# A change to a kernel

A Trainium2 kernel in raw Bass. Each change is traced through the code before it is run; then its result is given, and at the end why.

## The inputs

From the reference program:

~~~python
D_MODEL = 1024
BATCH = 1
SEQ = 1024
DEPTH = 2
DEC_BATCH = 1
DEC_SEQ = 64
PAST_LEN = 256
CHUNK = 64
HEAD_DIM = 64
D_MIX = D_MODEL
RMS_EPS = 1e-6
NEG_INF = -1e30
N_EVEN = (DEPTH + 1) // 2
N_ODD = DEPTH // 2
H_A = (D_MIX // 2) // HEAD_DIM
KVH_A = 2
G_A = H_A // KVH_A
WINDOW = 128
A_LEFT = WINDOW // CHUNK
A_KEEP = min(WINDOW, PAST_LEN)
T5_BUCKETS = 32
T5_MAX_DIST = 128
C_B = D_MIX // 2
H_B = C_B // HEAD_DIM
DECAY_LORA = 64
ICLR_LORA = 64
VRES_LORA = 32
GATE_LORA = 128
LNX_EPS = 64e-5
B_SPLITS = (C_B, DECAY_LORA, C_B, C_B, ICLR_LORA, GATE_LORA)
B_PROJ = sum(B_SPLITS)
H_C = (D_MIX // 2) // HEAD_DIM
C_LEFT = 8
C_KEEP = min(C_LEFT * CHUNK, PAST_LEN)
REL_CLIP = 128
C_D = D_MIX // 2
CONV_W = 31
LN_EPS = 1e-5
D_FF = -(-8 * D_MODEL // (3 * 256)) * 256
E_SPLITS = (H_A * HEAD_DIM, KVH_A * HEAD_DIM, KVH_A * HEAD_DIM, B_PROJ)
O_SPLITS = (H_C * HEAD_DIM, H_C * HEAD_DIM, H_C * HEAD_DIM, 2 * C_D)
E_IN = sum(E_SPLITS)
O_IN = sum(O_SPLITS)
~~~

The reference program's inputs, by name, type and shape:

~~~text
x_prompt: float32 [1, 1024, 1024]
x_sample: float32 [1, 64, 1024]
cache_a_k: float32 [1, 1, 128, 2, 64]
cache_a_v: float32 [1, 1, 128, 2, 64]
state_b_wkv: float32 [1, 1, 8, 64, 64]
state_b_shift: float32 [1, 1, 1792]
cache_c_k: float32 [1, 1, 256, 8, 64]
cache_c_v: float32 [1, 1, 256, 8, 64]
state_d_conv: float32 [1, 1, 30, 512]
norm_mix_g: float32 [2, 1024]
norm_ffn_g: float32 [2, 1024]
norm_final_g: float32 [1024]
t5_table: float32 [32, 8]
w_in_e: float32 [1, 1024, 2560]
w_out_e: float32 [1, 1024, 1024]
a_sink: float32 [1, 8]
b_mu: float32 [1, 1792]
b_w0: float32 [1, 512]
b_w2: float32 [1, 64, 512]
b_a0: float32 [1, 512]
b_a2: float32 [1, 64, 512]
b_g2: float32 [1, 128, 512]
b_kk: float32 [1, 512]
b_ka: float32 [1, 512]
b_rk: float32 [1, 8, 64]
b_lnx_w: float32 [1, 512]
b_lnx_b: float32 [1, 512]
b_v0: float32 [0, 512]
b_v1: float32 [0, 512, 32]
b_v2: float32 [0, 32, 512]
w_in_o: float32 [1, 1024, 2560]
w_out_o: float32 [1, 1024, 1024]
c_rel_table: float32 [1, 8, 257]
d_dw_w: float32 [1, 31, 512]
d_dw_b: float32 [1, 512]
d_ln_g: float32 [1, 512]
d_ln_b: float32 [1, 512]
ffn_w_gate: float32 [2, 1024, 2816]
ffn_w_up: float32 [2, 1024, 2816]
ffn_w_down: float32 [2, 2816, 1024]
~~~

## The kernel

This version passes the check below. Parts that the changes do not touch are left out, as marked.

~~~python
from contextlib import ExitStack
import numpy as np
import concourse.bass as bass
from concourse import mybir
F32 = mybir.dt.float32
F32R = mybir.dt.float32r
ACT = mybir.ActivationFunctionType
ALU = mybir.AluOpType
AX = mybir.AxisListType.X
ds = bass.ds
P = 128
D = 1024
KT = D // P
SEQ = 1024
DEC = 64
NT = SEQ + DEC
CHUNK = 64
HD = 64
PAIRS = 4
GROUPS = [(0, 384), (384, 384), (768, 320)]
NG = len(GROUPS)
# ... lines 22 to 30 left out
BLOCKS = 9
WAVE = 3
SLOTS = 3
TURN_LAG, VALUE_LAG = 2, 3
TAPS_CONV, TAPS_ATT = 5, 6
# ... lines 36 to 44 left out
UW = 2 * (TAPS - 1) + NT
ZW = UW - (TAPS - 1)
VEC_A, VEC_C = 384, 768
def repeat(eng, start, end, body):
    if end - start <= 1:
        for i in range(start, end):
            body(i)
    else:
        with eng.Fori(start, end) as i:
            body(i)
class Chain:
# ... lines 56 to 65 left out
    def loop(self, start, end, per, body):
        if end - start <= 1:
            for i in range(start, end):
                body(i)
            return
        first = self.n
        with self.eng.Fori(start, end) as i:
            self.extra = (i - start) * per
            body(i)
        assert self.n - first == per, (self.n - first, per)
        self.extra = 0
        self.n = first + per * (end - start)
def trunk(nc, d):
    ctx = ExitStack()
    with ctx:
        def at(name, shape, offset, dt=F32):
            return nc.alloc_sbuf_tensor_at(name, shape, dt, offset=offset, align_bytes=4)
# ... lines 83 to 92 left out
        h_hi = at("h_hi", [P, KT, NT], H0, F32R)
        h_lo = at("h_lo", [P, KT, NT], H0 + KT * tok, F32R)
        sumsq = at("sumsq", [P, NT], TMP0)
        rstd = at("rstd", [P, NT], TMP0 + tok)
        o = TMP0 + 2 * tok
        gate_t = at("gate_t", [P, NG, 384], o)
        up_t = at("up_t", [P, 2, 384], o + 4608)
        hid_t = at("hid_t", [P, 2, 384], o + 7680)
        shift_t = at("shift_t", [P, 2, W1], o)
        sq_t = gate_t
        x = at("x", [P, KT, NT], BIG0)
        hid0 = BIG0 + 8 * 4 * PBW
        hid_hi = at("hid_hi", [P, HID, NT], hid0, F32R)
        hid_lo = at("hid_lo", [P, HID, NT], hid0 + HID * tok, F32R)
        pb = at("pb", [P, NPB, PBW], BIG0)
        akvq = at("akvq", [P, 6, NT], BIG0 + NPB * 4 * PBW)
        cproj = at("cproj", [P, 12, NT], BIG0)
        u_buf = at("u_buf", [P, 4, UW], BIG0 + 12 * tok)
        z_buf = at("z_buf", [P, 4, NT], BIG0 + 12 * tok + 16 * UW)
        w_raw = [at(f"w_raw{s}", [P, KT, P], WR0 + s * 4 * D) for s in range(2)]
        w_hi = [at(f"w_hi{s}", [P, KT, P], WR0 + (2 + s) * 4 * D, F32R) for s in range(2)]
        w_lo = [at(f"w_lo{s}", [P, KT, P], WR0 + (4 + s) * 4 * D, F32R) for s in range(2)]
# ... lines 115 to 117 left out
        def const(name, shape):
            t = at(name, shape, cursor[0])
            cursor[0] += 4 * int(np.prod(shape[1:]))
            return t
        ident = const("ident", [P, P])
# ... lines 123 to 138 left out
        zc = at("zc", [P, ZW], zc0)
        vec_sb = const("vec_sb", [P, VEC_A + VEC_C])
# ... lines 141 to 154 left out
        y_mid = at("y_mid", [P, W1], sa0)
        y_var = at("y_var", [P, W1], sa0 + 4 * W1)
# ... lines 157 to 159 left out
        akv = [const("akv0", [P, 2, WAVE, HD]), at("akv1", [P, 2, WAVE, HD], zc0)]
        sa += [at("sa1", [P, 2, WAVE, 6, CHUNK], spare0)]
        tm1 = spare0 + 4 * 2 * WAVE * 6 * CHUNK
        tm += [[at(f"tm1{b}", [P, 4, P], tm1 + 16 * P * b if b < 2 else zc0 + 24 * HD) for b in range(WAVE)]]
        assert tm1 + 2 * 16 * P <= spare_end and 6 * HD + 4 * P <= VEC_A + VEC_C
# ... lines 165 to 170 left out
        bk_hat = const("bk_hat", [P, 2, WAVE * P])
        decay_end = const("decay_end", [P, 2 * BLOCKS])
        wa2 = const("wa2", [P, PAIRS * P])
        g2 = const("g2", [P, PAIRS * P])
        centre = const("centre", [P, P])
        state_in = const("state_in", [P, PAIRS, HD])
        state_out = const("state_out", [P, 2, PAIRS, HD])
        assert cursor[0] <= BIG0 , (cursor[0], BIG0)
        def attention_memory(tag, nb, heads, cache_blocks, v_width, heads_k, pt_blocks, vt_slots):
            cursor[0] = H0
            cols = nb * P + heads
            m = {}
            for name, shape in [("s", [P, SLOTS, 2, cols]), ("bias", [P, 8, cols]), ("vt", [P, vt_slots, BLOCKS, P]),
                                ("k_cache", [P, heads_k, cache_blocks * P]), ("v_cache", [P, cache_blocks, v_width]),
                                ("pt", [P, 2, pt_blocks, P]), ("diag", [P, SLOTS, 2, P]),
                                ("stat", [P, SLOTS, 3, 2])]:
                m[name] = const(f"{tag}_{name}", shape)
            assert cursor[0] <= BIG0, (cursor[0], BIG0)
# ... lines 189 to 194 stand in the diff
        cursor[0] = hid0
        pick_a = const("pick_a", [P, VEC_A])
        pick_c = const("pick_c", [P, 3, VEC_C])
        table_a = const("table_a", [P, 8])
        table_c = const("table_c", [P, 3, 8])
        sq_first = const("sq_first", [P, KT, NT])
        assert cursor[0] <= WR0, (cursor[0], WR0)
        PS = ctx.enter_context(nc.psum_tensor("PS", [P, 8, 512], F32))
        x_home = nc.dram_tensor("x_home", (P, KT, NT), F32, kind="Internal").ap()
        vec_rows = [nc.dram_tensor(f"vec_rows{i}", (8, P, n), F32, kind="Internal") for i, n in enumerate((VEC_A, VEC_C))]
        names = """first_sums first_squares gains_loaded consts_loaded w_loaded0 w_loaded1 w_hi_ready w_lo_ready product_done evac_done
            h_hi_ready h_lo_ready sq_done sum_done stat_done stat_read ms_ready rstd_ready gate_ready
            u_ready hid_ready hid_hi_ready hid_lo_ready dve_chain barrier stored x_saved y_ready
            vec_done vec_copied vec_stored
            rw_loaded squashed low_done sg_ready cum_ready exp_ready ksq_ready
            kks_ready ss_done log_ready root_ready affine_ready ymid_ready rk_ready bonus_done hat_ready tm_done tm_ready ab_done sa_ready
            x_init bt_ready y_done ysb_ready xprod_done xadd akv_done akv_ready wz_done wz_ready reff_done
            r_ready mh_done mdiag_ready hbd_ready mbd_ready s_init s_done s_new yb_done y_stored mean_done
            yc_ready var_done vroot_ready zg_done gated state_ready
            cache_loaded mask_ready u_edge cstate_loaded lnm_done z_ready lnc_ready lnv_done lnr_ready lnq_ready lnz_ready silu_ready""".split()
        sm = {n: sem(n) for n in names}
        at_names = "zero_col vtr_done vt_ready sc_done max_ready exp_done inv_ready diag_ready pt_done pt_ev pv_done o_ev"
        at_sems = [{n: sem(f"{tag}_{n}") for n in at_names.split()} for tag in "ac"]
        bias_loaded = [sem(f"bias_loaded{m}") for m in range(PAIRS)]
# ... lines 219 to 230 left out
        S_IN = [0, 2 + 2 * len(FFN_GROUPS)]
        def stage_groups(layer):
            first = S_IN[layer] + 2
            return [(first + 2 * i, first + 2 * i + 1, k0, kn) for i, (k0, kn) in enumerate(FFN_GROUPS)]
# ... lines 235 to 239 left out
        def pe_tile(pe, n, slot, kn, hi, lo, before=None):
# ... lines 241 to 255 left out
        def pe_stage(pe, s, hi, lo, before=None, norm=None):
# ... lines 257 to 269 left out
        def pe_first(pe):
# ... lines 271 to 280 left out
            for bank, c0, cn in ((6, 0, 512), (7, 512, VEC_C - 512)):
# ... lines 282 to 306 left out
        def sp_tile(sp, s, slot, i):
            name, _, kn, first = stages[s]
# ... lines 309 to 311 left out
            src = d[name][i + first, :, :, :] if not name.startswith("w_d") else d[name][i, :, first:first + kn, :]
            sp.dma_start(w_raw[slot][:, 0:kn, :], src).then_inc(w_loaded[slot], 16)
# ... lines 314 to 375 left out
        def dve_h(dve, norm, h, order, first):
            for n, (i, g) in enumerate(order):
                c0, cn = GROUPS[g]
                dve.wait_ge(sm["h_hi_ready"], first + (n + 1))
# ... lines 380 to 397 left out
        def act_first(act):
            def part(g, first, end):
                act_h(act, 0, 0, [(i, g) for i in range(first, end)])
# ... lines 401 to 428 left out
        def act_rstd(act, norm):
# ... lines 430 to 432 left out
            for g, (c0, cn) in enumerate(GROUPS):
                act.wait_ge(sm["ms_ready"], norm * NG + g + 1)
                act.activation(rstd[:, c0:c0 + cn], rstd[:, c0:c0 + cn], ACT.Exp, scale=-0.5)\
# ... lines 436 to 451 left out
        def dve_in_even(dve, chain):
            dve_rstd(dve, 0)
            for n, (bank, to, cn) in enumerate(((7, 0, VEC_A), (6, VEC_A, 512), (7, VEC_A + 512, VEC_C - 512))):
                dve.wait_ge(sm["vec_done"], n + 1)
                dve.tensor_scalar(vec_sb[0:8, to:to + cn], PS[0:8, bank, 0:cn], HD ** 0.5, None, ALU.mult)\
# ... lines 457 to 477 left out
                for t in range(NPB * i // 6, NPB * (i + 1) // 6):
                    if t >= 2:
                        chain.wait(shifted[t - 2])
                    chain(dve.tensor_tensor(shift_t[:, t % 2, :], pb[:, t, 0:W1], pb[:, t, 1:PBW], ALU.subtract))
                    ins = dve.scalar_tensor_tensor(pb[:, t, 1:PBW], shift_t[:, t % 2, :], mu[:, t:t + 1],
                                                   pb[:, t, 1:PBW], ALU.mult, ALU.add)
                    shifted.append(chain.step(ins))
            chain.wait(shifted[-1])
        def dve_in_odd(dve, taps):
            s = S_IN[1]
            dve_rstd(dve, 2)
            dve_first_rstd(dve, 2)
            dve.memset(u_buf[:, :, 0:TAPS - 1], 0.0).then_inc(sm["u_edge"], 1)
            for i in range(20):
                n = i + bases[s]
                if i >= 8:
                    if i == 8:
# ... lines 495 to 501 stand in the diff
                    if j:
                        dve.wait_ge(sm["u_ready"], j * NG)
                    for g, (c0, cn) in enumerate(GROUPS):
                        dve_scaled(dve, n, 0, g, gate_t[:, g, 0:cn])
                    taps(TAPS_CONV, j)
                    continue
                for g, (c0, cn) in enumerate(GROUPS):
                    if g == 2:
                        dve.wait_ge(sm["u_ready"], j * NG + 1)
                    dve_scaled(dve, n, 1, g, up_t[:, g % 2, 0:cn])
                    dve.wait_ge(sm["evac_done"], n * NG + g + 1)
                    dve.wait_ge(sm["gate_ready"], j * NG + (FT * NG + g + 1))
                    if g < NG - 1:
                        dve.tensor_tensor(u_buf[:, j, TAPS - 1 + c0:TAPS - 1 + c0 + cn],
                                          up_t[:, g % 2, 0:cn], gate_t[:, g, 0:cn], ALU.mult)\
                           .then_inc(sm["u_ready"], 1)
                    else:
                        dve.tensor_tensor(u_buf[:, j, TAPS - 1 + c0:TAPS - 1 + SEQ],
                                          up_t[:, g % 2, 0:PC], gate_t[:, g, 0:PC], ALU.mult)
                        dve.tensor_tensor(u_buf[:, j, 2 * (TAPS - 1) + SEQ:UW],
                                          up_t[:, g % 2, PC:cn], gate_t[:, g, PC:cn], ALU.mult)\
                           .then_inc(sm["u_ready"], 1)
                dve.wait_ge(sm["u_ready"], j * NG + NG)
                taps(TAPS_CONV, j + 1)
# ... lines 526 to 535 left out
        def dve_hidden(dve, s, layer, k0, kn):
            def tile(j):
# ... lines 538 to 543 left out
                for g, (c0, cn) in enumerate(GROUPS):
                    if g == 2:
                        dve.wait_ge(sm["hid_ready"], j * NG + (v0 + 1))
                    dve_scaled(dve, n + 1, 1, g, up_t[:, g % 2, 0:cn])
# ... lines 548 to 551 left out
                    dve.tensor_tensor(hid_t[:, g % 2, 0:cn], up_t[:, g % 2, 0:cn], gate_t[:, g, 0:cn],
# ... lines 553 to 555 left out
        def act_hidden(act, s, layer, k0, kn):
            gate = act_gate(act, ACT.Silu, bases[s])
            def work(j, slot):
# ... lines 559 to 561 left out
                for g, (c0, cn) in enumerate(GROUPS):
                    act.wait_ge(sm["hid_ready"], j * NG + (NG * (layer * FT + k0) + g + 1))
                    act.activation(hid_hi[:, ds(j, 1), c0:c0 + cn], hid_t[:, g % 2, 0:cn], ACT.Copy)\
                       .then_inc(sm["hid_hi_ready"], 1)
            act_stage(act, s, work)
        def pool_hidden(pool, s, layer, k0, kn):
            def work(j, slot):
                if not slot:
                    return
                for g, (c0, cn) in enumerate(GROUPS):
                    pool.wait_ge(sm["hid_hi_ready"], j * NG + (NG * (layer * FT + k0) + g + 1))
                    pool.tensor_tensor(hid_lo[:, ds(j, 1), c0:c0 + cn], hid_t[:, g % 2, 0:cn],
# ... lines 574 to 576 left out
        def dve_residual(dve, s, after=None):
# ... lines 578 to 587 left out
        def concat_source(layer, i, g):
# ... lines 589 to 594 left out
            t = z_buf[:, i - 4, :] if i >= 4 else akvq[:, 2 + i, :] if layer == 0 else cproj[:, 8 + i, :]
            return [((c0, c0 + cn), t[:, c0:c0 + cn])]
        def act_concat(act, layer):
            for i, g in by_group:
                for (a, b), src in concat_source(layer, i, g):
                    ins = act.activation(h_hi[:, i, a:b], src, ACT.Copy)
                ins.then_inc(sm["h_hi_ready"], 1)
        def dve_concat(dve, layer, first):
            for n, (i, g) in enumerate(by_group):
                dve.wait_ge(sm["h_hi_ready"], first + n + 1)
                for (a, b), src in concat_source(layer, i, g):
                    ins = dve.tensor_tensor(h_lo[:, i, a:b], src, h_hi[:, i, a:b].bitcast(F32), ALU.subtract)
# ... lines 607 to 629 left out
        def rwkv_act(act):
# ... lines 631 to 641 left out
            def decay_gate(p):
# ... lines 643 to 645 left out
                act.activation(thirds(at_rt[:, 0, 0:W1]), PS[:, 0:3, 0:G3], ACT.Sigmoid, bias=rw_par[:, p, 0:1])\
                   .then_inc(sm["sg_ready"], 1)
            def rate_gate(p):
# ... lines 649 to 651 left out
                act.activation(thirds(bonus[:, 0:W1]), PS[:, 0:3, 0:G3], ACT.Sigmoid, bias=rw_par[:, p, 1:2])\
                   .then_inc(sm["sg_ready"], 1)
            def norm_log(p):
                act.wait_ge(sm["ss_done"], p + 1)
                act.activation(thirds(kk_[:, 0:W1]), PS[:, 0:3, 0:G3], ACT.Ln, bias=rw_eps[:, 0:1])\
                   .then_inc(sm["log_ready"], 1)
                act.wait_ge(sm["sg_ready"], 2 * p + 2)
                act.activation(kh[:, 0:W1], bonus[:, 0:W1], ACT.Identity, scale=rw_par[:, p, 3:4],
                               bias=rw_par[:, p, 7:8]).then_inc(sm["affine_ready"], 1)
# ... lines 661 to 665 left out
            def main(p, f):
                if p is not None:
                    act.wait_ge(sm["log_ready"], 2 * p if p else 1)
                    act.activation(kk_[:, 0:W1], kk_[:, 0:W1], ACT.Exp, scale=-0.5).then_inc(sm["root_ready"], 1)
                    act.wait_ge(sm["cum_ready"], p + 1)
                    act.activation(pinv[:, 0:W1], kt_[:, 0:W1], ACT.Exp, scale=DECAY).then_inc(sm["exp_ready"], 1)
                    act.activation(at_rt[:, 0, 0:W1], at_rt[:, 0, 0:W1], ACT.Exp, scale=-DECAY)\
# ... lines 673 to 676 left out
                if p is not None:
                    act.activation(at_rt[:, 1, 0:W1], kt_[:, 0:W1], ACT.Exp, scale=-DECAY).then_inc(sm["exp_ready"], 1)
                if f is not None:
                    act.wait_ge(sm["var_done"], f + 1)
                    act.activation(thirds(y_var), PS[:, 0:3, 0:G3], ACT.Ln, scale=1.0 / HD, bias=rw_eps[:, 1:2])\
                       .then_inc(sm["log_ready"], 1)
                    act.wait_ge(sm["log_ready"], 2 * f + 3 if p is not None else 2 * PAIRS)
                    act.activation(y_var[:, :], y_var[:, :], ACT.Exp, scale=-0.5).then_inc(sm["vroot_ready"], 1)
# ... lines 685 to 739 left out
        def rwkv_pe(pe):
# ... lines 741 to 743 left out
            def spread(lhs, rows, rhs, bank):
                for g in range(3):
                    last = pe.matmul(PS[:, bank + g, 0:G3], lhs, rhs[rows, g * G3:(g + 1) * G3],
# ... lines 747 to 781 left out
            def token_major(m, w, b):
# ... lines 783 to 785 left out
                for i in range(4):
                    last = pe.transpose(PS[:, TM_BANKS[b], i * P:(i + 1) * P], sources[i], ident[:, :])
# ... lines 788 to 876 left out
            def inside(w, q):
                s, t = sa[w % 2], tm[w % 2]
                for b in range(WAVE):
                    to = slice(b * CHUNK, (b + 1) * CHUNK)
                    for p, h in quads:
                        pe.matmul(PS[halves[h], 6 + p, to], t[b][halves[p], 3, halves[h]], s[halves[p], h, b, 3, :],
                                  start=b == 0, stop=False, skip_group_check=True)
                    for p, h in quads:
                        pe.matmul(PS[halves[h], 6 + p, to], wz[halves[p], h, b, 1, :], s[halves[p], h, b, 1, :],
# ... lines 886 to 963 left out
        def rwkv_dve(dve, chain):
# ... lines 965 to 969 left out
            dve.scalar_tensor_tensor(centre[:, :], head_ones[:, :], -1.0 / HD, ident[:, :], ALU.mult, ALU.add)
# ... lines 971 to 978 left out
            def scan(p, first, count):
                if first == 0:
                    dve.wait_ge(sm["sg_ready"], 2 * p + 1)
                for c in range(first, min(first + count, NC)):
# ... lines 983 to 1031 left out
            def hats(w):
                for blk, n, c0 in wave_runs(w):
                    ends = decay_end[:, 2 * (WAVE * w + blk):2 * (WAVE * w + blk + n)]
                    for i, src in enumerate((bt_, kt_)):
                        ins = dve.tensor_tensor(
                            bk_hat[:, i, blk * P:(blk + n) * P].rearrange("p (a c) -> p a c", c=CHUNK),
                            src[:, c0:c0 + n * P].rearrange("p (a c) -> p a c", c=CHUNK),
                            ends.unsqueeze(2).broadcast_to([P, 2 * n, CHUNK]), ALU.mult)
                ins.then_inc(sm["hat_ready"], 1)
            def phase(m, back, front):
# ... lines 1042 to 1055 left out
                def new_state(c):
                    dve.wait_ge(sm["s_done"], 17 * m + (6 * back + c + 1))
                    to = 2 * WAVE if back == 2 and c == 3 else c + 1
                    dve.tensor_tensor(s_all[:, to, :], PS[:, 4, 0:HD], h_all[:, c, :], ALU.add)\
# ... lines 1060 to 1119 left out
                        bt_mask(l + 1)
                    if back is not None and 2 * l < steps:
                        new_state(2 * l)
                    for h in range(2):
                        dve.wait_ge(sm["xprod_done"], 10 * qf + (2 * l + h + 1))
                        products = slice(WAVE * CHUNK, 2 * WAVE * CHUNK)
                        if l < LEVELS - 2:
                            dst = xx[:, h, :, :, :].rearrange("p a b c -> p a (b c)")
                            ins = dve.tensor_tensor(dst, PS[:, 2 * h:2 * h + 2, products], dst, ALU.add)
                        else:
                            dst = xx[:, h, 1, :, :].rearrange("p b c -> p (b c)")
                            ins = dve.tensor_tensor(dst, PS[:, 2 * h + 1, products], dst, ALU.add)
                        ins.then_inc(sm["xadd"], 1)
                    if back is not None and 2 * l + 1 < steps:
                        new_state(2 * l + 1)
                    if l == 3 and front < 2:
                        dve.wait_ge(sm["tm_done"], 3 * qf + 3)
                        hats(front + 1)
# ... lines 1138 to 1144 stand in the diff
                return P, n, 0, n * P
            return DEC, 0, cfg["cache"], cfg["cache"] * P + DEC
        def key_blocks(cfg, b):
            rows, own, cached, width = shape_of(cfg, b)
            if own:
                return [(h, i, P) for h in range(2) for i in range(own)]
            return [(h, i, P) for h in range(2) for i in range(cached)] + [(h, cached, DEC) for h in range(2)]
        def turns_through(cfg, n):
            return sum((len(key_blocks(cfg, i % BLOCKS)) + 3) // 4 for i in range(n))
        def each_step(*parts):
            for t in range(STEPS + max(lag for _, lag in parts)):
                for part, lag in parts:
                    if 0 <= t - lag < STEPS:
                        part(t - lag)
        def att_pe(pe, cfg):
            mem, nb, se = cfg["mem"], cfg["nb"], cfg["sems"]
            if cfg["sink"]:
                for bank in range(4):
                    pe.matmul(PS[:, bank, nb * P:nb * P + 1], ident[:, :], x0_mask[:, 0:1], start=True, stop=True)
            def scores(n):
                m, b = divmod(n, BLOCKS)
                rows, own, cached, width = shape_of(cfg, b)
# ... lines 1167 to 1178 left out
                for src, to, count in parts:
                    for c0 in range(0, count, 512):
                        cn = min(512, count - c0)
                        for h in range(2):
                            col = cfg["score_bank"](n, h) * 512 + to + c0
                            last = pe.matmul(PS[0:rows, col // 512, col % 512:col % 512 + cn],
                                             cfg["q"](m)[halves[h], b * P:b * P + rows], src(h, c0, cn),
                                             start=True, stop=True)
                last.then_inc(se["sc_done"], 1)
            def norm_sums(n):
                for src, first, done, ready in ((z_buf, MEAN_STEP, sm["lnm_done"], None),
                                                (ln_t, VAR_STEP, sm["lnv_done"], sm["lnq_ready"])):
                    g = n - first
                    if not 0 <= g <= 4:
                        continue
                    if g:
                        pe.wait_ge(sm["lnc_ready"] if ready is None else sm["lnr_ready"], g)
# ... lines 1196 to 1198 left out
                    if ready is None:
                        pe.wait_ge(sm["z_ready"], 1)
                    else:
                        pe.wait_ge(ready, g + 1)
                    for i in range(4):
                        last = pe.matmul(PS[:, 1, P:P + QN], ones[:, :], src[:, i, g * QN:(g + 1) * QN],
                                         start=i == 0, stop=i == 3)
                    last.then_inc(done, 1)
            def turn_v(n):
# ... lines 1208 to 1210 left out
                rows = P if b < BLOCKS - 1 else DEC
# ... lines 1212 to 1215 left out
                pe.transpose(PS[0:rows, 7, 0:P], cfg["v"](m)[:, b * P:b * P + rows], ident[:, :])\
                  .then_inc(se["vtr_done"], 1)
            def turn(n):
                m, b = divmod(n, BLOCKS)
                rows = shape_of(cfg, b)[0]
                blocks = key_blocks(cfg, b)
                k = turns_through(cfg, n)
                first = cfg["first_col"](shape_of(cfg, b)[1])
                for i, (h, kb, keys) in enumerate(blocks):
# ... lines 1225 to 1228 left out
                    last = pe.matmul(PS[0:keys, 4 + (k + i // 4) % 3, (i % 4) * P:(i % 4) * P + rows],
                                     mem["s"][0:rows, n % SLOTS, h, first + kb * P:first + kb * P + keys],
                                     mem["diag"][0:rows, n % SLOTS, h, 0:rows], start=True, stop=True)
                    if i % 4 == 3 or i == len(blocks) - 1:
                        last.then_inc(se["pt_done"], 1)
            def values(n):
                m, b = divmod(n, BLOCKS)
                rows, own, cached, width = shape_of(cfg, b)
# ... lines 1237 to 1242 left out
                vt = mem["vt"][:, m % cfg["vt_slots"], :, :]
                for i in range(count):
                    for h in range(2):
# ... lines 1246 to 1253 left out
                        last = pe.matmul(PS[halves[h], 7, 0:rows], v, mem["pt"][0:keys, n % 2, at_block, 0:rows],
                                         start=i == 0, stop=i == count - 1, skip_group_check=True)
                last.then_inc(se["pv_done"], 1)
            each_step((scores, 0), (turn_v, 0), (turn, TURN_LAG), (values, VALUE_LAG))
        def att_act(act, cfg):
            mem, se = cfg["mem"], cfg["sems"]
            st = mem["stat"]
            def exps(n):
                m, b = divmod(n, BLOCKS)
                rows, own, _, width = shape_of(cfg, b)
                first, end = cfg["soft_cols"](own, width)
                i = n % SLOTS
                for h in range(2):
                    act.wait_ge(se["max_ready"], 2 * n + h + 1)
                    act.activation(mem["s"][0:rows, i, h, first:end], mem["s"][0:rows, i, h, first:end], ACT.Exp,
                                   scale=-1.0, bias=st[0:rows, i, 0, h:h + 1], accum_out=st[0:rows, i, 1, h:h + 1])\
                       .then_inc(se["exp_done"], 1)
            def evac(n):
                b = n % BLOCKS
                rows = shape_of(cfg, b)[0]
                blocks = key_blocks(cfg, b)
                k = turns_through(cfg, n)
                for c0 in range(0, len(blocks), 4):
                    act.wait_ge(se["pt_done"], k + c0 // 4 + 1)
                    if c0 == 0 and n >= 2:
                        act.wait_ge(se["pv_done"], n - 1)
                    piece = blocks[c0:c0 + 4]
                    bank = 4 + (k + c0 // 4) % 3
                    for keys in (P, DEC):
                        own = [i for i, e in enumerate(piece) if e[2] == keys]
                        if own:
                            a, z = own[0], own[-1] + 1
                            ins = act.activation(mem["pt"][0:keys, n % 2, c0 + a:c0 + z, 0:rows],
# ... lines 1287 to 1299 stand in the diff
                    ins = dve.tensor_scalar(two[:, :, nb * P:nb * P + 1], sink[:, 2 * m:2 * m + 2].unsqueeze(2),
                                            HD ** 0.5, None, ALU.mult)
                ins.then_inc(sm["mask_ready"], 1)
            def soft_scores(n):
                m, b = divmod(n, BLOCKS)
                rows, own, cached, width = shape_of(cfg, b)
                i = n % SLOTS
                blocks = own if own else cached + 1
                bias0 = (nb - blocks) * P
                first, end = cfg["soft_cols"](own, width)
                if b == 0 and m == 0:
                    masks(0)
                if b == 0:
                    dve.wait_ge(sm["mask_ready"], cfg["masks"] + m + 1)
                if b == 4 and m + 1 < PAIRS:
                    masks(m + 1)
                dve.wait_ge(se["sc_done"], n + 1)
                if n >= SLOTS:
                    dve.wait_ge(se["pt_done"], turns_through(cfg, n - SLOTS + 1))
                for h in range(2):
                    bank = cfg["score_bank"](n, h)
# ... lines 1321 to 1327 stand in the diff
            def norm_read(n):
                g = n - MEAN_STEP
                if 0 <= g < 4:
                    dve.wait_ge(sm["lnm_done"], g + 1)
                    z = z_buf[:, :, g * QN:(g + 1) * QN]
                    dve.scalar_tensor_tensor(z, PS[:, 1:2, P:P + QN].broadcast_to([P, 4, QN]), -1.0 / 512, z,
                                             ALU.mult, ALU.add).then_inc(sm["lnc_ready"], 1)
                g = n - VAR_STEP
                if 0 <= g < 4:
                    dve.wait_ge(sm["lnv_done"], g + 1)
                    dve.tensor_scalar(ln_r[:, g * QN:(g + 1) * QN], PS[:, 1, P:P + QN], 1.0 / 512, LN_EPS,
# ... lines 1339 to 1345 stand in the diff
                dve.wait_ge(se["exp_done"], 2 * n + 2)
                dve.reciprocal(st[0:rows, i, 2, :], st[0:rows, i, 1, :]).then_inc(se["inv_ready"], 1)
                dve.wait_ge(se["inv_ready"], n + 1)
                for h in range(2):
                    dve.tensor_scalar(mem["diag"][0:rows, i, h, 0:rows], ident[0:rows, 0:rows],
                                      st[0:rows, i, 2, h:h + 1], None, ALU.mult).then_inc(se["diag_ready"], 1)
            def stage_v(n):
                m, b = divmod(n, BLOCKS)
                if cfg["shared_v"] and m:
                    return
                rows = P if b < BLOCKS - 1 else DEC
                dve.wait_ge(se["vtr_done"], n + 1)
                dve.tensor_copy(mem["vt"][0:rows, m % cfg["vt_slots"], b, :], PS[0:rows, 7, 0:P])\
                   .then_inc(se["vt_ready"], 1)
            def out(n):
                m, b = divmod(n, BLOCKS)
                rows = shape_of(cfg, b)[0]
                dve.wait_ge(se["pv_done"], n + 1)
                dve.tensor_copy(cfg["q"](m)[:, b * P:b * P + rows], PS[:, 7, 0:rows]).then_inc(se["o_ev"], 1)
            each_step((stage_v, 0), (soft_scores, 0), (diagonal, 1), (out, VALUE_LAG), (more_taps, 0))
        TAP_LIST = [(m, t) for m in range(PAIRS) for t in range(TAPS)]
        def conv_taps(dve, chain):
            state = {"next": 0, "last": None}
            def run(count, tiles=PAIRS):
                for _ in range(count):
                    if state["next"] == len(TAP_LIST) or TAP_LIST[state["next"]][0] >= tiles:
                        return
                    m, t = TAP_LIST[state["next"]]
                    state["next"] += 1
                    if state["last"]:
                        chain.wait(state["last"])
                    else:
                        dve.wait_ge(sm["u_edge"], 1)
                        dve.wait_ge(sm["cstate_loaded"], 16)
                    weight = conv_par[:, m, t:t + 1]
                    if t == 0:
                        ins = dve.tensor_scalar(zc[:, :], u_buf[:, m, t:t + ZW], weight, conv_par[:, m, TAPS:TAPS + 1],
                                                ALU.mult, ALU.add)
                    elif t < TAPS - 1:
                        ins = dve.scalar_tensor_tensor(zc[:, :], u_buf[:, m, t:t + ZW], weight, zc[:, :],
                                                       ALU.mult, ALU.add)
                    else:
                        for a, b, z0 in ((0, SEQ, 0), (ZW - DEC, ZW, SEQ)):
                            ins = dve.scalar_tensor_tensor(z_buf[:, m, z0:z0 + b - a], u_buf[:, m, t + a:t + b], weight,
                                                           zc[:, a:b], ALU.mult, ALU.add)
# ... lines 1391 to 1413 stand in the diff
        cfg_a = dict(nb=2, cache=1, mem=mem_a, sems=at_sems[0], sink=True, norm=False, caches=32, biases=16, masks=0, shared_v=True, vt_slots=1,
# ... lines 1415 to 1421 stand in the diff
        cfg_c = dict(nb=5, cache=2, mem=mem_c, sems=at_sems[1], sink=False, norm=True, caches=64, biases=32, masks=PAIRS, shared_v=False, vt_slots=2,
# ... lines 1423 to 1428 stand in the diff
        block = ctx.enter_context(nc.Block())
        @block.sync
        def _(sp):
            sp.dma_start(whole(gains), d["gains"]).then_inc(sm["gains_loaded"], 16)
            for g, (c0, cn) in enumerate(GROUPS):
                sp.dma_start(x[:, :, c0:c0 + cn], d["x"][:, :, c0:c0 + cn]).then_inc(x_loaded[g], 16)
                if g < 2:
                    sp_tile(sp, 0, g, g)
            n_const = 0
            for name, t in (("ones", ones), ("pick_a", pick_a), ("pick_c", pick_c), ("table_a", table_a),
                            ("table_c", table_c), ("mu", mu), ("shift_in", shift_in), ("rw_par", rw_par),
                            ("ident", ident), ("flip", flip), ("head_ones", head_ones), ("sa_mask", sa_mask),
                            ("level_mask", level_mask), ("eye", eye), ("x0_mask", x0_mask), ("conv_par", conv_par), ("sink", sink)):
                sp.dma_start(whole(t), d[name]).then_inc(sm["consts_loaded"], 16)
                n_const += 16
            assert n_const == N_CONST
            for i in range(2, 20):
                sp_tile(sp, 0, i % 2, i)
                if i >= 4:
                    if i == 4:
                        sp.wait_ge(sm["vec_copied"], 3)
                    which, hd = divmod(i - 4, 8)
                    c0, cn = ((0, VEC_A), (VEC_A, VEC_C))[which]
                    sp.dma_start(vec_rows[which].ap()[hd:hd + 1, :, :],
                                 vec_sb[hd:hd + 1, c0:c0 + cn].unsqueeze(1).broadcast_to([1, P, cn]))\
                      .then_inc(sm["vec_stored"], 16)
            sp_first(sp, 1)
            sp.wait_ge(sm["vec_stored"], 256)
            sp.wait_ge(sm["barrier"], 4)
            for t, name in ((wa2, "wa2"), (g2, "g2"), (state_in, "state_in")):
                sp.dma_start(whole(t), d[name]).then_inc(sm["rw_loaded"], 16)
            sp.dma_start(d["out_akv"], akvq[:, 0:2, NT - 192:NT]).then_inc(sm["stored"], 16)
            sp.wait_ge(sm["barrier"], 8)
# ... lines 1462 to 1472 stand in the diff
            attention_loads(mem_a, 0, 2, VEC_A, "a_kc", "a_vc")
            sp.wait_ge(sm["barrier"], 12)
            for g, (c0, cn) in enumerate(GROUPS):
                sp.dma_start(x[:, :, c0:c0 + cn], d["x"][:, :, c0:c0 + cn]).then_inc(x_loaded[g], 16)
            sp_rest(sp, 1)
            for s in range(2, S_IN[1]):
                sp_first(sp, s)
                sp_rest(sp, s)
            sp_first(sp, S_IN[1])
            sp.wait_ge(sm["evac_done"], (x_from[2] + KT) * NG)
            sp.dma_start(u_buf[:, :, TAPS - 1 + SEQ:2 * (TAPS - 1) + SEQ], d["conv_in"])\
# ... lines 1484 to 1489 stand in the diff
            sp.dma_start(d["out_ckv"], cproj[:, 0:8, 512:NT]).then_inc(sm["stored"], 16)
            sp.dma_start(d["out_conv"][:, :, 0, :], u_buf[:, :, SEQ:SEQ + TAPS - 1]).then_inc(sm["stored"], 16)
            sp.dma_start(d["out_conv"][:, :, 1, :], u_buf[:, :, UW - TAPS + 1:UW]).then_inc(sm["stored"], 16)
            sp.wait_ge(sm["barrier"], 20)
            sp.wait_ge(sm["stored"], 96)
            for g, (c0, cn) in enumerate(GROUPS):
                sp.dma_start(x[:, :, c0:c0 + cn], x_home[:, :, c0:c0 + cn]).then_inc(x_loaded[g], 16)
            sp_rest(sp, S_IN[1] + 1)
            for s in range(S_IN[1] + 2, len(stages)):
                sp_first(sp, s)
                sp_rest(sp, s)
            for g, (c0, cn) in enumerate(GROUPS):
                sp.wait_ge(sm["y_ready"], KT * (g + 1))
                sp.dma_start(d["out_y"][:, :, c0:c0 + cn], x[:, :, c0:c0 + cn]).then_inc(sm["stored"], 16)
            sp.wait_ge(sm["stored"], 96 + 48)
        @block.tensor
        def _(pe):
            pe_first(pe)
# ... lines 1508 to 1528 left out
        def _(act):
# ... lines 1530 to 1552 left out
            act_rstd(act, 2)
            def conv_gate(j, slot):
                if slot:
                    return
                for g, (c0, cn) in enumerate(GROUPS):
                    act.wait_ge(sm["evac_done"], j * (2 * NG) + (bases[S_IN[1]] * NG + g + 1))
                    act.activation(gate_t[:, g, 0:cn], gate_t[:, g, 0:cn], ACT.Sigmoid).then_inc(sm["gate_ready"], 1)
            base = bases[S_IN[1]]
            def splits(j):
                for slot in range(2):
                    act_hi(act, j, slot, base + 2, KT)
            def conv_pair(j):
                for slot in range(2):
                    conv_gate(j, slot)
                    act_hi(act, j, slot, base + 2, KT)
            repeat(act, 0, 4, conv_pair)
            repeat(act, 4, 9, splits)
            for slot in range(2):
# ... lines 1571 to 1577 stand in the diff
            ffn(1, groups1, 3, 5)
            act_rstd(act, 4)
        @block.gpsimd
        def _(pool):
            def squares(norm):
                return lambda j, slot: pool_sq(pool, norm, 2 * j + slot)
            pool_lo(pool, 0, 0, KT)
            pool_lo(pool, 1, 1, KT)
            pool.wait_ge(sm["consts_loaded"], N_CONST)
            pool_stage(pool, 0)
            sync_all("pool", pool)
            rwkv_pool(pool)
            sync_all("pool", pool)
            sync_all("pool", pool)
            pool_sq_start(pool, 1)
            pool_stage(pool, 1, squares(1))
            for n, (sg, sd, k0, kn) in enumerate(groups0):
                pool_hidden(pool, sg, 0, k0, kn)
# ... lines 1596 to 1612 left out
        def _(dve):
# ... lines 1614 to 1623 left out
            att_dve(dve, cfg_a)
            sync_all("dve", dve)
            dve_concat(dve, 0, KT * NG)
            for g in range(NG):
                dve.wait_ge(x_loaded[g], 32)
            dve_residual(dve, 1)
            def ffn(layer, groups, norm, h):
                dve_h(dve, norm, h, by_group, h * KT * NG)
                dve_rstd(dve, norm)
                dve_first_rstd(dve, norm)
                for n, (sg, sd, k0, kn) in enumerate(groups):
                    dve_hidden(dve, sg, layer, k0, kn)
                    last = n == len(groups) - 1 and layer == 0
                    dve_residual(dve, sd, (lambda i: dve_h(dve, 2, 3, [(i, g) for g in range(NG)],
                                                           i * NG + 3 * KT * NG)) if last else None)
            ffn(0, groups0, 1, 2)
            taps = conv_taps(dve, chain)
            dve_in_odd(dve, taps)
# ... lines 1642 to 1648 stand in the diff
                dve.wait_ge(x_loaded[g], 48)
            dve_residual(dve, S_IN[1] + 1)
            ffn(1, groups1, 3, 5)
            dve_rstd(dve, 4)
            for g, (c0, cn) in enumerate(GROUPS):
                dve.wait_ge(sm["rstd_ready"], 4 * NG + g + 1)
                for i in range(KT):
                    dve.scalar_tensor_tensor(x[:, i, c0:c0 + cn], x[:, i, c0:c0 + cn], gains[:, 4, i:i + 1],
                                             rstd[:, c0:c0 + cn], ALU.mult, ALU.mult).then_inc(sm["y_ready"], 1)
def weight_tiles(w):
    k, m = w.shape
    return w.reshape(k // P, P, m // P, P).transpose(2, 1, 0, 3)
def feature_major(t):
    return t.T.reshape(t.shape[1] // P, P, t.shape[0]).transpose(1, 0, 2)
def shape_constants():
    i = np.arange(P)
    s, t = i[:, None], i[None, :]
    c = {"ident": np.eye(P), "flip": np.eye(P)[::-1], "ones": np.ones((P, P)), "head_ones": s // HD == t // HD}
    s, t = i[:, None] % CHUNK, i[None, :CHUNK]
    before, upto = s < t, s <= t
# ... lines 1669 to 1676 left out
    nb = 16
    exact = nb // 2
    n = np.abs(rel)
    nf = np.maximum(n, exact).astype(np.float32)
    large = exact + (np.log(nf / exact) / np.log(128 / exact) * (nb - exact)).astype(np.int32)
    bucket = np.where(rel > 0, nb, 0) + np.where(n < exact, n, np.minimum(large, nb - 1))
    c["pick_a"] = i[:, None] == bucket[None, :]
    dist = np.clip(639 - np.arange(VEC_C), -128, 128) + 128
    c["pick_c"] = (np.arange(3 * P)[:, None] == dist[None, :]).reshape(3, P, VEC_C).transpose(1, 0, 2)
# ... lines 1686 to 1760 left out
~~~

## The check

Each version is built for the chip and then run in the instruction-level simulator with its race detector on. The run must end, and the outputs must be finite and agree with the reference within bounds. A version can fail by a data race, a semaphore race, a deadlock, NaN or inf, wrong values, a read of memory that it has not written, or a refusal by the build. The simulator fills memory that was never written with NaN and refuses most reads of bytes that still belong to an earlier tile.

## Change 1, to the kernel above

~~~diff
--- before.py
+++ after.py
@@ -189,6 +189,7 @@
             return m
         mem_a = attention_memory("a", 2, 1, 1, P, 1, 4, 1)
         mem_c = attention_memory("c", 5, 0, 2, 4 * P, 4, 10, 2)
+        bias_first = at("c_bias_first", [P, 2, 5 * P], o)
         ln_t = const("ln_t", [P, 4, NT])
         ln_r = const("ln_r", [P, NT])
         assert cursor[0] <= BIG0, (cursor[0], BIG0)
@@ -495,7 +496,8 @@
                         dve.wait_ge(sm["x_saved"], 16)
                     for g, (c0, cn) in enumerate(GROUPS):
                         dve_scaled(dve, n, i % 2, g, cproj[:, i - 8, c0:c0 + cn])
-                    taps(TAPS_ATT)
+                    if i < 19:
+                        taps(TAPS_ATT)
                     continue
                 j = i // 2
                 if i % 2 == 0:
@@ -1138,7 +1140,7 @@
             over_pairs(pre, main, phase)
         STEPS = PAIRS * BLOCKS
         QN = NT // 4
-        MEAN_STEP, VAR_STEP = 16, 24
+        MEAN_STEP, VAR_STEP, ROOT_STEP = 20, 25, 30
         def shape_of(cfg, b):
             if b < BLOCKS - 1:
                 n = min(b + 1, cfg["nb"])
@@ -1287,13 +1289,25 @@
                                                  PS[0:keys, bank, a * P:z * P]
                                                  .rearrange("p (a c) -> p a c", c=P)[:, :, 0:rows], ACT.Copy)
                     ins.then_inc(se["pt_ev"], 1)
-            each_step((exps, 0), (evac, TURN_LAG))
+            def norm(n):
+                if n == ROOT_STEP:
+                    ln_root(act)
+                if n == STEPS - 2:
+                    ln_silu(act, range(1))
+                if n == STEPS - 1:
+                    ln_silu(act, range(1, 4))
+            if cfg["norm"]:
+                act.activation(ln_r[:, 0:1], ident[:, 0:1], ACT.Exp)
+                each_step((exps, 0), (evac, TURN_LAG), (lambda n: norm(n) if n == ROOT_STEP else None, 0),
+                          (lambda n: norm(n) if n != ROOT_STEP else None, TURN_LAG))
+            else:
+                each_step((exps, 0), (evac, TURN_LAG))
         def att_dve(dve, cfg, taps=None):
             mem, nb, se = cfg["mem"], cfg["nb"], cfg["sems"]
             st = mem["stat"]
             def masks(m):
                 dve.wait_ge(bias_loaded[m], cfg["biases"])
-                two = mem["bias"][:, 2 * m:2 * m + 2, :]
+                two = cfg["bias"](m)
                 dve.memset(two[0:HD, :, nb * P - CHUNK:nb * P], NEG)
                 ins = dve.memset(two[HD:P, :, 0:CHUNK], NEG)
                 if cfg["sink"]:
@@ -1321,7 +1335,7 @@
                     dve.tensor_tensor_reduce(
                         mem["s"][0:rows, i, h, first:end],
                         PS[0:rows, bank:bank + 2, :].rearrange("p a c -> p (a c)")[:, first:end],
-                        mem["bias"][0:rows, 2 * m + h, cfg["bias_col"](bias0, first):cfg["bias_col"](bias0, first) + end - first],
+                        cfg["bias"](m)[0:rows, h, cfg["bias_col"](bias0, first):cfg["bias_col"](bias0, first) + end - first],
                         -HD ** -0.5, 3e38, ALU.add, ALU.min, st[0:rows, i, 0, h:h + 1]).then_inc(se["max_ready"], 1)
                 if cfg["norm"]:
                     norm_read(n)
@@ -1339,7 +1353,12 @@
                                       ALU.mult, ALU.add).then_inc(sm["lnr_ready"], 1)
             def more_taps(n):
                 if cfg["norm"]:
-                    taps(3 if n == MEAN_STEP - 1 else 2)
+                    taps(4 if n == MEAN_STEP - 1 else 1 if n >= 3 else 0)
+                    if ROOT_STEP < n <= ROOT_STEP + 4:
+                        i = n - ROOT_STEP - 1
+                        dve.wait_ge(sm["lnz_ready"], 2)
+                        dve.tensor_tensor(z_buf[:, i, :], z_buf[:, i, :], ln_r[:, :], ALU.mult)\
+                           .then_inc(sm["lnc_ready"], 1)
             def diagonal(n):
                 rows = shape_of(cfg, n % BLOCKS)[0]
                 i = n % SLOTS
@@ -1391,23 +1410,20 @@
                     state["last"] = chain.step(ins)
                     if state["next"] == len(TAP_LIST):
                         chain.wait(state["last"])
-                        dve.memset(up_t[:, 0, 0:1], 0.0).then_inc(sm["z_ready"], 1)
+                        dve.memset(hid_t[:, 1, 383:384], 0.0).then_inc(sm["z_ready"], 1)
             return run
-        def ln_dve(dve):
-            dve.wait_ge(sm["lnz_ready"], 2)
-            for i in range(4):
-                dve.tensor_tensor(z_buf[:, i, :], z_buf[:, i, :], ln_r[:, :], ALU.mult).then_inc(sm["lnc_ready"], 1)
         def ln_pool(pool):
             for g in range(4):
                 pool.wait_ge(sm["lnc_ready"], g + 1)
                 z = z_buf[:, :, g * QN:(g + 1) * QN]
                 pool.tensor_tensor(ln_t[:, :, g * QN:(g + 1) * QN], z, z, ALU.mult).then_inc(sm["lnq_ready"], 1)
-        def ln_act(act):
+        def ln_root(act):
             act.wait_ge(sm["lnr_ready"], 4)
             act.activation(ln_r[:, :], ln_r[:, :], ACT.Ln).then_inc(sm["lnz_ready"], 1)
             act.wait_ge(sm["lnz_ready"], 1)
             act.activation(ln_r[:, :], ln_r[:, :], ACT.Exp, scale=-0.5).then_inc(sm["lnz_ready"], 1)
-            for i in range(4):
+        def ln_silu(act, tiles):
+            for i in tiles:
                 act.wait_ge(sm["lnc_ready"], 4 + i + 1)
                 act.activation(z_buf[:, i, :], z_buf[:, i, :], ACT.Silu, scale=conv_par[:, i, TAPS + 1:TAPS + 2],
                                bias=conv_par[:, i, TAPS + 2:TAPS + 3]).then_inc(sm["silu_ready"], 1)
@@ -1415,7 +1431,7 @@
                      v_turns=BLOCKS, score_sets=2, score_bank=lambda n, h: 2 * (n % 2) + h,
                      first_col=lambda own: P if own == 1 else 0,
                      soft_cols=lambda own, width: (P if own == 1 else 0, 2 * P + 1),
-                     bias_col=lambda bias0, first: first,
+                     bias_col=lambda bias0, first: first, bias=lambda m: mem_a["bias"][:, 2 * m:2 * m + 2, :],
                      keys=lambda m: akvq[:, 0, :], k_cache=lambda m: mem_a["k_cache"][:, 0, :],
                      q=lambda m: akvq[:, 2 + m, :], v=lambda m: akvq[:, 1, :],
                      v_cache=lambda m: mem_a["v_cache"][:, :, :])
@@ -1423,6 +1439,7 @@
                      v_turns=STEPS, score_sets=1, score_bank=lambda n, h: 2 * h,
                      first_col=lambda own: 0, soft_cols=lambda own, width: (0, width),
                      bias_col=lambda bias0, first: bias0,
+                     bias=lambda m: mem_c["bias"][:, 2 * m:2 * m + 2, :] if m else bias_first[:, :, :],
                      keys=lambda m: cproj[:, m, :], k_cache=lambda m: mem_c["k_cache"][:, m, :],
                      q=lambda m: cproj[:, 8 + m, :], v=lambda m: cproj[:, 4 + m, :],
                      v_cache=lambda m: mem_c["v_cache"][:, :, m * P:(m + 1) * P])
@@ -1462,11 +1479,14 @@
             sp.dma_start(d["out_state"], state_out[:, :, :, :]).then_inc(sm["stored"], 16)
             sp.dma_start(d["out_shift"], shift_out[:, :, :]).then_inc(sm["stored"], 16)
             sp.wait_ge(sm["stored"], 48)
+            def load_bias(m, to, which, nb, length):
+                src = bass.AP(tensor=vec_rows[which], offset=2 * m * P * length + P - 1,
+                              ap=[[length - 1, P], [P * length, 2], [1, nb * P]])
+                sp.dma_start(to, src).then_inc(bias_loaded[m], 16)
             def attention_loads(mem, which, nb, length, kc, vc):
                 for m in range(PAIRS):
-                    src = bass.AP(tensor=vec_rows[which], offset=2 * m * P * length + P - 1,
-                                  ap=[[length - 1, P], [P * length, 2], [1, nb * P]])
-                    sp.dma_start(mem["bias"][:, 2 * m:2 * m + 2, 0:nb * P], src).then_inc(bias_loaded[m], 16)
+                    if m or which == 0:
+                        load_bias(m, mem["bias"][:, 2 * m:2 * m + 2, 0:nb * P], which, nb, length)
                     if m == 0:
                         sp.dma_start(mem["k_cache"][:, :, :], d[kc]).then_inc(sm["cache_loaded"], 16)
                         sp.dma_start(mem["v_cache"][:, :, :], d[vc]).then_inc(sm["cache_loaded"], 16)
@@ -1484,6 +1504,8 @@
               .then_inc(sm["cstate_loaded"], 16)
             sp.dma_start(x_home, x[:, :, :]).then_inc(sm["x_saved"], 16)
             sp_rest(sp, S_IN[1])
+            sp.wait_ge(sm["u_ready"], 4 * NG)
+            load_bias(0, bias_first[:, :, :], 1, 5, VEC_C)
             sp_first(sp, S_IN[1] + 1)
             sp.wait_ge(sm["barrier"], 16)
             attention_loads(mem_c, 1, 5, VEC_C, "c_kc", "c_vc")
@@ -1571,7 +1593,6 @@
                 act_hi(act, 0, slot, bases[S_IN[1] + 1], KT)
             sync_all("act", act)
             att_act(act, cfg_c)
-            ln_act(act)
             sync_all("act", act)
             act_concat(act, 1)
             act_stage(act, S_IN[1] + 1)
@@ -1642,7 +1663,6 @@
             dve.wait_ge(sm["evac_done"], bases[S_IN[1] + 1] * NG)
             sync_all("dve", dve)
             att_dve(dve, cfg_c, taps)
-            ln_dve(dve)
             sync_all("dve", dve)
             dve_concat(dve, 1, 4 * KT * NG)
             for g in range(NG):
~~~

### Trace

1. Hunks in order.
- `bias_first`: a new fixed alias [P, 2, 640] fp32 at `o`, 5120 bytes.
- `dve_in_odd`: `taps(TAPS_ATT)` is skipped at i = 19.
- Constants: MEAN_STEP 16→20, VAR_STEP 24→25, new ROOT_STEP 30.
- `att_act`: a dummy Exp into `ln_r[:, 0:1]`, then the root and silu work folded into the steps.
- `masks` and `soft_scores`: the bias comes through `cfg["bias"](m)`.
- `more_taps`: new counts, and the z multiply at steps 31 to 34.
- The z_ready memset moves from `up_t` to `hid_t[:, 1, 383:384]`.
- `ln_dve` is removed; `ln_act` is split into `ln_root` and `ln_silu`.
- `load_bias` is split out, with an early load for m = 0 after `u_ready` >= 12.
- The standalone calls `ln_act(act)` and `ln_dve(dve)` are removed.

2. Bytes of `bias_first`. `gate_t` is o to o+4608 and `up_t` is o+4608 to o+7680, so the alias covers all of `gate_t` and 512 bytes of `up_t` slot 0. Does the early DMA overwrite live data? It is issued after `sp.wait_ge(sm["u_ready"], 4 * NG)`, which is 12. The twelfth increment belongs to the last multiply of j = 3, the last printed reader of `gate_t` and `up_t` in this stage. Tiles 8 to 19 write `cproj`. That closes the overwrite on the printed lines.

3. `ln_t` against `bias_first`. The sizes of mem_c are 15360 + 20480 + 9216 + 4096 + 4096 + 10240 + 3072 + 72 = 66632 bytes, so `ln_t` spans H0+66632 to H0+84040 and `ln_r` ends at H0+88392. The lines placing TMP0 are left out. If TMP0 follows the two h buffers (69632 bytes), `o` is H0+78336, and `bias_first` lies inside `ln_t` and below `ln_r`. The last read of `bias_first` is at n = 8. `ln_t` is first written by `ln_pool` after `lnc_ready` 1, at n = 20 or later, so the two lifetimes do not meet. Under the same placement, the new memset target is at H0+89084, past `ln_r`.

4. `bias_loaded[0]` gets 16 from mem_a and 16 from the early load. cfg_c waits for 32 and cfg_a for 16, and the second load is issued one barrier later. In the SP queue the wait for `u_ready` 12 follows `sp_rest(sp, S_IN[1])`, whose tiles run to 19, and u is finished at tile 7. That wait cannot hold the queue for ever. Shapes [P, 2, 640] match on both sides.

5. Are the taps finished before their consumer needs them? `z_ready` is incremented only when `state["next"] == len(TAP_LIST)`, and TAP_LIST has PAIRS × TAPS entries. The definition of TAPS is left out, but CONV_W = 31 and the layout `UW = 2 * (TAPS - 1) + NT` fits TAPS = 31. The total is therefore 4 × 31 = 124.

6. Taps in `dve_in_odd`, tile by tile.
- i = 0: `taps(5, 0)`; the first entry has m = 0 >= tiles = 0, so it returns with none.
- i = 1: `taps(5, 1)` gives 5.
- i = 2: `taps(5, 1)` gives 10.
- i = 3 to 7: 15, 20, 25, 30, 35. After i = 0 the tile limit never bites, since entry 31 onward (m = 1) is reached at i = 7 with tiles = 4.
- i = 8 to 18: 11 calls of 6 give 66, for a total of 101.
- i = 19: skipped by `if i < 19`.

The passing version had 107 here, then 2 per step from n = 0, and finished its 124 at n = 8, well before its MEAN_STEP of 16.

7. Taps in attention C, from `taps(4 if n == MEAN_STEP - 1 else 1 if n >= 3 else 0)`.
- n = 0, 1, 2: none, total 101.
- n = 3: 102. n = 10: 109. n = 18: 117 (16 single taps).
- n = 19: four taps, 121.
- n = 20, 21, 22: 122, 123, 124.

So the last tap, and with it `z_ready`, falls in `more_taps(22)`.

8. Who needs `z_ready` first? On PE, `norm_sums` with first = MEAN_STEP has g = 0 at n = 20, and waits `pe.wait_ge(sm["z_ready"], 1)` before the matmuls that increment `lnm_done`. On DVE, `soft_scores(20)` calls `norm_read(20)`, where g = 0 and `dve.wait_ge(sm["lnm_done"], g + 1)` waits for 1.

The DVE order of a step is `(stage_v, 0), (soft_scores, 0), (diagonal, 1), (out, VALUE_LAG), (more_taps, 0)`. So `norm_read(20)` stands before `more_taps(20)` in the DVE queue, which the Trainium skill describes as strict FIFO.

At that point 121 taps are issued and three are missing. DVE waits for `lnm_done`; PE cannot produce it without `z_ready`; DVE would give `z_ready` two steps later. This is a cycle. It does not depend on where the left-out lines call `norm_sums`, because the DVE wait alone blocks the remaining taps.

9. Could another caller supply the three taps? The printed body of `dve_in_odd` ends its loop with `taps(TAPS_CONV, j + 1)`; ten lines after it are left out, so a further call there cannot be seen. Between `dve_in_odd(dve, taps)` and `att_dve(dve, cfg_c, taps)` stand only the `evac_done` wait and the barrier. Nothing printed supplies them.

10. Remaining places, assuming the cycle were absent.
- Mean steps are 20 to 23, and the g = 4 visit at 24 precedes VAR_STEP 25, so the two uses of `PS[:, 1, P:P + QN]` stay apart.
- `lnr_ready` reaches 4 at DVE step 28, and `ln_root` waits for it at ACT step 30.
- DVE waits `lnz_ready` 2 in steps 31 to 34. ACT issues the root after `exps(30)` and `evac(28)`, which need only earlier DVE work.
- `ln_silu` at lagged n = 34 and 35 waits `lnc_ready` 5 to 8, reached at DVE step 34.
- The dummy Exp writes `ln_r[:, 0:1]`, and DVE overwrites that column only after many `exp_done` waits.

None of these shows a second fault.

11. Weighing. The early bias load, the aliasing and the folded layer norm all hold on the printed lines. The tap budget does not: 101 + 16 + 4 = 121 of 124 before DVE blocks in `norm_read(20)`. The block is certain on every schedule, since it follows from program order on one queue and a semaphore that only later instructions of that queue raise. The doubt left is the unseen definition of TAPS and the ten lines after the loop of `dve_in_odd`. The forecast is a deadlock at step 20 of attention C, with PE at `z_ready` and DVE at `lnm_done`.

Verdict before the run: it deadlocks (chance of passing: 5 in 100).

### Result

The version deadlocked.

~~~text
DeadlockException: Deadlock detected!
simulate(): machine quiescent with 40 timeline(s) still parked — deadlock:
  core 0 I-10452: parked on SemWait { wait: SyncWait { sync_type: semaphore, id: 184, ant_name: Some("z_ready"), wait_mode: sem_ge_imm, wait_value: Some(1), wait_reg: None }, receive_overhead_ns: 29 }
  core 0 I-15548: parked on SemWait { wait: SyncWait { sync_type: semaphore, id: 207, ant_name: Some("c_max_ready"), wait_mode: sem_ge_imm, wait_value: Some(41), wait_reg: None }, receive_overhead_ns: 8 }
[cut]
~~~

## Trying a fix

Step 8 found this cycle: `z_ready` 1 is PE's mean-step wait. ACT's `c_max_ready` 41 is 2·20 + 1, so DVE likely stops at `sc_done`, before `norm_read(20)`; its line is cut. The new `taps` counts leave three taps; step 19 must drain them.

~~~diff
--- before.py
+++ after.py
@@ -1354,5 +1354,5 @@
             def more_taps(n):
                 if cfg["norm"]:
-                    taps(4 if n == MEAN_STEP - 1 else 1 if n >= 3 else 0)
+                    taps(len(TAP_LIST) if n == MEAN_STEP - 1 else 1 if n >= 3 else 0)
                     if ROOT_STEP < n <= ROOT_STEP + 4:
                         i = n - ROOT_STEP - 1
~~~

At step 19 `run` now issues every remaining tap and returns at the end of `TAP_LIST`, so 117 becomes 124 and `z_ready` rises before any wait of step 20. Nothing DVE needs through step 19 comes from PE after its `z_ready` wait. Steps 0 to 2 and tile 19 stay free of taps. The risk is a fault further on in the folded norm, which has not run yet; the counts printed there agree. Chance of passing: 88 in 100.

The patched version passed the check.

The pass confirms that draining `TAP_LIST` at step 19 cures the fault; the patched version was not run on a chip. Up to seven taps fall in that step. "DVE likely stops at `sc_done`" guesses at left-out lines and misses `stage_v(20)`, which comes first: likely `vtr_done` 21. "Step 19 must drain them" is too strong: one tap each at n = 0, 1 and 2 would also do.

## Why change 1 failed

A wait must not stand ahead, in one queue, of the work that meets it, directly or through another engine's wait. The page "PSUM — Partial Sum Buffer" of the Trainium skill makes VectorE's queue strict FIFO, so a chip would hang too. Before the change, more taps in `dve_in_odd` and two per step finished the list well ahead of the first mean step.

The trace in hindsight. Steps 6 to 8 decided it: their tap counts recount correctly.

Step 8's "DVE waits for `lnm_done`" and step 11's "DVE at `lnm_done`" are false for this run, as is step 11's "before DVE blocks in `norm_read(20)`". The reduces that raise `max_ready` precede `norm_read(n)` in `soft_scores`, and ACT still waited for the first of step 20. DVE stopped earlier, likely at `vtr_done` in `stage_v(20)`: PE raises it in `turn_v(20)`, after `scores(20)`. Where `norm_sums` is called is left out. The taps are missing all the same, but the cycle closes through that earlier wait and not through `lnm_done`.

Steps 5 and 9 rested on left-out lines for TAPS and for a further taps call. The deadlock shows that taps were missing before step 20, as they forecast. The pass does not fix their number, since the patched version drains whatever is left. Step 3's placement of TMP0 stays an assumption. The trace named no second fault, and the run showed none.

To carry over. When work spread over loop steps is rebudgeted, find the first wait in the issuing engine's queue that cannot be met, directly or through another engine, until the work is complete, and check that the parts ahead of that wait add up to all of it.
